# A change to a kernel

A Trainium2 kernel in raw Bass. Each change is traced through the code before it is run; then its result is given, and at the end why.

## The inputs

From the reference program:

~~~python
D_MODEL = 1024
BATCH = 1
SEQ = 256
DEPTH = 1
PLE_DIM = 256
MOBA_HEADS = 8
MOBA_HEAD_DIM = D_MODEL // 16
MOBA_WIDTH = MOBA_HEADS * MOBA_HEAD_DIM
MOBA_BLOCK = 256
MOBA_TOPK = 3
MOBA_Q_CHUNK = 64
RET_HEADS = 4
RET_HEAD_DIM = D_MODEL // 8
RET_WIDTH = RET_HEADS * RET_HEAD_DIM
RET_CHUNK = 256
MIX_WIDTH = MOBA_WIDTH + RET_WIDTH
IN_PROJ_WIDTH = 3 * MOBA_WIDTH + 4 * RET_WIDTH
SEQ_PAD_MULTIPLE = 256
D_FF = 2816
CONV_WIDTH = 3
RMS_EPS = 1e-6
GN_EPS = 1e-5
CHUNK = 64
EPS = 1e-6
ROPE_THETA = 10000.0
A_HEADS = 8
A_DK = 64
A_DV = 64
CONV_K = 4
B_HEADS = 8
B_KV_HEADS = 2
B_HD = 64
IDX_HEADS = 8
IDX_HD = 64
TOPK_MAX = 256
N_GROUPS = 4
EXPERTS_PER_GROUP = 4
N_EXPERTS = N_GROUPS * EXPERTS_PER_GROUP
TOPK_IN_GROUP = 2
D_EXPERT = 256
A_QK_W = A_HEADS * A_DK
A_V_W = A_HEADS * A_DV
B_Q_W = B_HEADS * B_HD
B_KV_W = B_KV_HEADS * B_HD
CONV_W = 2 * A_QK_W + A_V_W
D_IN = sum(n for _, n in IN_SPLITS)
_drawn_inputs = setup_inputs
def setup_inputs(seed=0):
    out = dict(first_inputs(seed))
    for name, value in second_inputs(seed + 1).items():
        if name != "x":
            out[name + "_2"] = value
    return out
def setup_inputs(seed=0):
    import zlib
    import numpy as np
    out = dict(_drawn_inputs(seed))
    spreads = {}
    factors = {'ret_norm': 3.156,
     'conv_b': 2.995,
     'ple_norm': 20.898,
     'b_gate_2': 8.0,
     'a_norm_g_2': 13.444,
     'b_router_group_2': 40.295,
     'b_router_expert_2': 20.314,
     'final_norm_g_2': 8.005,
     'norm2_g_2': 3.646}
    for name, (base, spread) in spreads.items():
        noise = np.random.default_rng([zlib.crc32(name.encode()), seed]).standard_normal(out[name].shape)
        drawn = base * np.exp(spread * noise) if base else spread * noise
        out[name] = jnp.asarray(drawn.astype(out[name].dtype))
    for name, factor in factors.items():
        out[name] = (out[name] * factor).astype(out[name].dtype)
    return out
~~~

## The kernel

This version passes the check below. Parts that the changes do not touch are left out, as marked.

~~~python
from contextlib import ExitStack
import numpy as np
import concourse.bass as bass
from concourse import mybir
from concourse.alu_op_type import AluOpType as ALU
F32 = mybir.dt.float32
F32R = mybir.dt.float32r
I32 = mybir.dt.int32
ACT = mybir.ActivationFunctionType
AX_X = mybir.AxisListType.X
P = 128
S = 256
NT = S // P
D = 1024
KD = D // P
HD = 64
# ... lines 17 to 21 left out
CHUNK = 64
# ... lines 23 to 27 left out
RMS_EPS = 1e-6
GN_EPS = 1e-5
# ... lines 30 to 57 left out
EXPERT_TILES = [(t, i) for t in range(TILES) for i in range(GROUP_EXPERTS) if t or i >= DENSE]
SLOT_ORDER = [(0, q) for q in range(4)]
# ... lines 60 to 134 left out
DELTA_SCALAR = {"decay": 2, "begin": 0, "scores": 0, "square": 1, "fourth": 1, "eighth": 1, "inverse": 0, "far": 1,
# ... lines 136 to 139 left out
    first, second = [("decay", 0), ("begin", 0)], [("decay", 1), ("begin", 1)]
# ... lines 141 to 145 left out
def delta_count(table, slots):
    short = sum(step in slots for step in (("old", 3), ("new", 3)))
    return sum(table[kind] for kind, _ in slots) - (short if table is DELTA_VECTOR else 0)
# ... lines 149 to 152 left out
HEAD_TICK = 19
DELTA_SLOTS = delta_slots()
# ... lines 155 to 168 left out
CON, CON_N = columns(("ident", P), ("rotate", P), ("head_sum", P), ("tri", P), ("upper", P), ("tri_c", CHUNK),
                     ("upper_c", CHUNK), ("near_c", CHUNK), ("near_tc", CHUNK), ("far_c", CHUNK), ("ident_c", CHUNK), ("key_limit", P), ("chunk_ones", P), ("prior", N_EXPERTS), ("dist", S), ("decay", RET_HEADS * S))
CON_KEPT = CON["dist"].start
# ... lines 172 to 200 left out
def shape_constants():
# ... lines 202 to 222 left out
    near = row // 16 == column // 16
# ... lines 224 to 233 left out
def program(nc, weights, smalls, x_in, p_in, vec_in, rows, con_in, slot_in, sel_in, pos_in, out):
    ctx = ExitStack()
    with ctx:
        made = {}
        def sem(name):
            if name not in made:
                made[name] = ctx.enter_context(nc.semaphore(name))
            return made[name]
# ... lines 242 to 262 left out
        tok3 = tok[:, :].rearrange("p (t n) -> p t n", t=NT)
        vec = sb("vec", VEC_N)
        row = sb("row", ROW_N)
        con = sb("con", CON_KEPT)
        stat = sb("stat", 160)
# ... lines 268 to 277 left out
        agg = stat[:, 112:128].rearrange("p (g s) -> p g s", s=2)
        bank = [ctx.enter_context(nc.psum_tensor(f"bank{i}", [P, 512], F32)) for i in range(8)]
# ... lines 280 to 293 left out
        (conv, act, ple, _, norm_row) = carve(1536, 2 * 512, 2 * 512, NT * D, NT * 512, D)
        conv = conv.rearrange("p (b f s) -> p b f s", b=2, s=S)
# ... lines 296 to 300 left out
        (aq, ak, av, az, gates) = carve(1536, 1024, 1024, 1024, 1024, 2 * KD * S)
        aq, ak, av, gates = (a.rearrange("p (f s) -> p f s", s=S) for a in (aq, ak, av, gates))
        az = az.rearrange("p (t n) -> p t n", t=NT)
# ... lines 304 to 319 left out
        delta = [[half_stream(t, g) for g in range(2)] for t in range(NT)]
# ... lines 321 to 327 left out
        for of, at, name in ((g_upper, 0, "g_upper_first"), (g_tri, 4 * PLE_CHUNKS * S, "g_tri_first")):
# ... lines 329 to 345 left out
        root_rows = root_row.unsqueeze(1).broadcast_to([P, 2, S])
# ... lines 347 to 383 left out
        logits, keys, first, second, masked = (routes(64 * i, NT * n) for i, n in enumerate((20, 16, 16, 16, 16)))
        group_one, group_exp, second_exp = routes(320, 8), routes(328, 8), route[:, 336:338]
        group_max, group_sum, best_key, top, top2, w_first, w_second = (route[:, 340 + 2 * i:342 + 2 * i] for i in range(7))
        def bank_part(i, at, c):
            return bank[i][:, at:at + 4 * c].rearrange("p (m c) -> p m c", c=c)
# ... lines 389 to 400 left out
        def _(sp):
# ... lines 402 to 441 left out
            sp.dma_start(out[0:P, :], tok3[:, 0, :]).then_inc(sem("stored"), 16)
# ... lines 443 to 457 left out
        def _(act_e):
# ... lines 459 to 468 left out
            def hi(q, base=0):
                n = base + q
                if isinstance(n, int) and n >= N_QUARTERS:
                    slot_hi_quarter(n - N_QUARTERS)
                    return
                act_e.wait_ge(sem(f"half_loaded{q % RING // 2}"), (base // RING + q // RING + 1) * 16)
                if not isinstance(n, int) or n >= RING:
                    act_e.wait_ge(sem("quarter_done"), n - (RING - 1))
                nc.scalar.activation(w_hi[:, ring(q)], raw[:, ring(q)], ACT.Copy).then_inc(sem("hi_done"), 1)
# ... lines 478 to 489 left out
            def second_squares():
# ... lines 491 to 495 left out
                nc.scalar.activation(stat[:, 2:4], stat[:, 0:2], ACT.Sqrt, bias=eps[:, 0:1]).then_inc(sem("norm_rooted"), 1)
# ... lines 497 to 510 left out
            def exp(n):
                p = moba_p[:, n % 2 * 384:(n % 2 + 1) * 384]
                for t, part in ((0, p[:, 0:P]), (1, p[:, P:384])):
                    act_e.wait_ge(sem("negated_ready"), 2 * n + t + 1)
                    i = 2 * (n % HEADS) + t
                    nc.scalar.activation(part, part, ACT.Exp, bias=stat[:, 32 + i:33 + i], scale=-1.0,
                                         accum_out=stat[:, 48 + i:49 + i]).then_inc(sem("p_ready"), 1)
# ... lines 518 to 528 left out
            hi(0)
            norm_hi(0, "attn_norm", range(2, 6))
            hi(1)
            norm_hi(0, "attn_norm", (6, 7))
            for q in range(2, LEAD):
                hi(q)
# ... lines 535 to 541 stand in the diff
                if 1 <= tick <= HEADS:
                    p_turned_copy(tick - 1)
                hi(q + LEAD)
                if 0 <= tick < HEADS:
                    exp(tick)
            def mix_hi(k, n, gain=None):
                act_e.wait_ge(sem("mix_turned"), n // 2 + 1)
                src = bank[4 + k // 2][:, (k % 2) * S:(k % 2 + 1) * S]
                nc.scalar.activation(g_hi[:, k, :], src, ACT.Copy, scale=1.0 if gain is None else gain)\
# ... lines 551 to 553 left out
            for t in range(NT):
                act_e.wait_ge(sem("quarter_done"), 4 * B_RG + 4)
                act_e.wait_ge(sem("roots_halved"), 1)
                nc.scalar.activation(rg_tanh[:, t, :], pair(6)[t][:, :], ACT.Tanh, scale=stat[:, 24 + t:25 + t])\
                    .then_inc(sem("rg_tanh_ready"), 1)
            for q in range(4 * B_WOUT, 4 * B_WOUT + 3):
                hi(q + LEAD)
            prepare_root()
            act_e.wait_ge(sem("other_sums"), 1)
            nc.scalar.activation(stat[:, 128:136], agg[:, :, 1], ACT.Sqrt, bias=eps[:, 1:2]).then_inc(sem("other_roots"), 1)
            for k in range(4, 8):
                mix_hi(k, k, v("ret_norm", k - 4))
            for q in range(4 * B_WOUT + 3, 4 * B_FFN - 1):
                hi(q + LEAD)
            norm_hi(1, "ffn_norm", range(4))
            hi(4 * B_FFN - 1 + LEAD)
            prepare_root()
            norm_hi(1, "ffn_norm", range(4, KD))
            act_e.wait_ge(sem("pair_free1"), 8)
# ... lines 573 to 575 left out
            def conv_first(b, i, n_up, f):
                for j in range(2):
                    act_e.wait_ge(sem("root_applied"), n_up * 2 + 1)
                    nc.scalar.activation(conv[:, i, j, :], pair_u[i][0][:, j * S:(j + 1) * S], ACT.Identity,
                                         bias=fvec("conv_b", f + j), scale=fvec("conv_w", (f + j) * 3 + 2))\
                        .then_inc(sem("conv_first"), 1)
            def fvec(name, i):
                return vec[:, bass.ds(i + VEC[name].start, 1)]
# ... lines 584 to 590 stand in the diff
            def ffn_up(i, q0, base, n_up, f):
                for q in range(4):
                    hi(q0 + q + LEAD, base)
                    if q == 1:
# ... lines 595 to 597 left out
            def ffn_step(base, n, f):
                ffn_up(0, 0, base, n, f)
                ffn_up(1, 4, base, n + 1, f + 2)
                for q in range(8, 12):
                    hi(q + LEAD, base)
# ... lines 603 to 607 left out
            for q in range(4 * B_PLE_DOWN, 4 * B_PLE_GATE):
                hi(q + LEAD)
# ... lines 610 to 612 left out
            hi(4 * B_PLE_GATE + LEAD)
            act_e.wait_ge(sem("x_summed"), 4)
            second_squares()
            def ple_tanh(c, t):
# ... lines 617 to 619 left out
                    act_e.wait_ge(sem("tile_ready"), 2 * TILE_NORMS.index(3) + 1)
# ... lines 621 to 623 left out
                nc.scalar.activation(gate, gate, ACT.Tanh, scale=stat[:, 26 + t:27 + t]).then_inc(sem("ple_tanh_ready"), 1)
            def gained_squares(c, t):
                act_e.wait_ge(sem("gained"), NT * c + t + 1)
                of = slice(c * 512, (c + 1) * 512)
                nc.scalar.activation(gain_squares[:, t, of], ple3[:, t, of], ACT.Square, scale=D ** -0.5,
                                     accum_out=tile_stat[:, t, 2 + c:3 + c]).then_inc(sem("tile_squares"), 1)
            def plain_squares(c, t):
                of = slice(c * 512, (c + 1) * 512)
                nc.scalar.activation(tok3[:, t, of], pair(22 + c)[t][:, :], ACT.Square, scale=D ** -0.5,
                                     accum_out=tile_stat[:, t, c:c + 1]).then_inc(sem(f"pair_free{c}"), 1)
# ... lines 634 to 637 left out
            for q in range(1, 4):
                hi(first + q)
# ... lines 640 to 642 left out
            for q in range(4, 6):
                hi(first + q)
            for t in range(NT):
                gained_squares(0, t)
# ... lines 647 to 655 stand in the diff
            norm_hi_tile(3, "norm1", 0, range(4))
# ... lines 657 to 664 stand in the diff
            norm_hi_tile(3, "norm1", 1, range(KD))
            for q in range(10, 12):
                hi(first + q)
            for t in range(NT):
                act_e.wait_ge(sem("quarter_done"), 4 * B_AZ + 4)
                nc.scalar.activation(tok3[:, t, 512:D], pair(24)[t][:, :], ACT.Tanh, scale=0.5).then_inc(sem("az_tanh_ready"), 1)
# ... lines 671 to 705 left out
            def delta_stage(n, stage, t, g):
                d, first = delta[t][g], 4 + 2 * g
                def copy(dst, src):
                    nc.scalar.copy(dst, src).then_inc(sem(f"delta_scalar{g}"), 1)
                if DELTA_SCALAR[stage]:
                    act_e.wait_ge(sem(f"delta_ready{g}"), n + 1)
                if stage == "square":
                    copy(d["square"], bank_part(first, 0, CHUNK))
                elif stage == "fourth":
                    copy(d["near"], bank_part(first, 0, CHUNK))
                elif stage == "eighth":
                    copy(d["square"], bank_part(first, 0, CHUNK))
                elif stage == "far":
                    copy(d["pair"], bank_part(first + 1, 0, P))
                elif stage == "solve":
                    own = slice(HD * g, HD * g + HD)
                    copy(w_t[t][own, :, :], bank_part(first, 0, P)[own, :, :])
            def delta_step(n, kind, t):
# ... lines 724 to 732 stand in the diff
                        delta_stage(n, kind, t, g)
            def root():
                act_e.wait_ge(sem("square_sums"), 1)
                act_e.wait_ge(sem("constants_made"), 3)
                sums = bank[4][:, 0:32].rearrange("p (t n) -> p t n", t=NT)
                for i in range(2):
                    of = slice(8 * i, 8 * i + 8)
                    nc.scalar.activation(roots[:, :, of], sums[:, :, of], ACT.Sqrt, scale=(float(HD), 1.0)[i],
# ... lines 741 to 743 left out
            for q in range(4 * B_IQ, 4 * B_WOUT2):
                tick = q - 4 * B_IQ
                if tick == 2:
# ... lines 747 to 749 left out
                    nc.scalar.activation(rate[:, :], row[:, ROW["a_log"]], ACT.Exp)
                    nc.scalar.activation(soft_b[:, :, :], soft_b[:, :, :], ACT.Exp).then_inc(sem("soft_made"), 1)
                    act_e.wait_ge(sem("soft_made"), 1)
                    nc.scalar.activation(soft_b[:, :, :], soft_b[:, :, :], ACT.Ln, bias=1.0).then_inc(sem("soft_made"), 1)
                if tick == 5:
                    act_e.wait_ge(sem("small_ready"), 2)
                    nc.scalar.activation(exp_g[:, :, :], bank[5][:, 0:NT * 24].rearrange("p (t n) -> p t n", t=NT), ACT.Exp)\
# ... lines 757 to 763 left out
                if tick in (16, 20, 24):
                    n = (tick - 16) // 4
                    conv2_first(n, (aq, ak, av)[n])
                if tick == 4 * (B_PROJ - B_IQ) + 2:
                    prepare_root()
                    act_e.wait_ge(sem("other_sums"), 2)
# ... lines 770 to 774 left out
                pairs = tick - HEAD_TICK
# ... lines 776 to 813 left out
            act_e.wait_ge(sem("pair_free1"), 40)
# ... lines 815 to 817 left out
            for t in range(NT):
                act_e.wait_ge(sem("x_normed"), NT * len(NORMED) + t + 1)
                nc.scalar.activation(tok_hi[t], tok3[:, t, :], ACT.Copy).then_inc(sem("tok_hi_done"), 1)
# ... lines 821 to 824 left out
            nc.scalar.activation(group_exp, group_exp, ACT.Exp).then_inc(sem("choice_exp"), 1)
            act_e.wait_ge(sem("choice_in_ready"), 2)
            nc.scalar.activation(second_exp, second_exp, ACT.Exp).then_inc(sem("choice_exp"), 1)
            for q in range(4, 8):
                hi(first + q + LEAD)
            for i in range(DENSE):
                act_e.wait_ge(sem("expert_gate_scaled"), i + 1)
                nc.scalar.activation(e_act[:, i, :], pair_u[i][0][:, :], ACT.Silu).then_inc(sem(f"pair_free{1 - i}"), 1)
# ... lines 833 to 878 left out
            for c in range(2):
                for t in range(NT):
                    act_e.wait_ge(sem("x_summed"), 8 + NT * c + t + 1)
                    of = slice(c * 512, (c + 1) * 512)
# ... lines 883 to 890 left out
            act_e.dma_start(out[P:2 * P, :], tok3[:, 1, :]).then_inc(sem("stored"), 16)
        @block.tensor
        def _(pe):
# ... lines 894 to 1087 left out
            for n, (c, f) in enumerate(WOUT_ORDER):
# ... lines 1089 to 1093 left out
                pe.wait_ge(sem("mix_lo_done"), 2 * f + 2)
# ... lines 1095 to 1136 left out
                        pe.wait_ge(sem("pair_free1"), n + 10)
# ... lines 1138 to 1165 left out
                    ins.then_inc(sem("tile_ready"), 1)
# ... lines 1167 to 1176 left out
            def small_project(norm, at, n, done, small_rows):
# ... lines 1178 to 1187 left out
                ins.then_inc(sem(done), 1)
# ... lines 1189 to 1226 left out
            def second_beside(tick):
# ... lines 1228 to 1235 left out
                pairs = tick - HEAD_TICK
# ... lines 1237 to 1254 left out
            def second_middle(tick):
# ... lines 1256 to 1260 left out
                if tick == HEAD_TICK + HEAD_PAIRS + 2:
                    for g in range(2):
                        pe.wait_ge(sem(f"delta_scalar{g}"), delta_count(DELTA_SCALAR, DELTA_SLOTS[:1]))
# ... lines 1264 to 1286 left out
            def spread_roots(i):
# ... lines 1288 to 1290 left out
                for f in range(2):
                    for t in range(NT):
                        of = roots_wide[i // 2][:, t, (4 * (i % 2) + 2 * f) * HD:(4 * (i % 2) + 2 * f + 2) * HD]
                        ins = mm(bank[4 + i % 2][:, f * S + t * P:f * S + (t + 1) * P], of, ident, start=True, stop=True)
                ins.then_inc(sem("roots_spread"), 1)
            def delta_await(n, groups):
                for g in groups:
                    pe.wait_ge(sem(f"delta_scalar{g}"), delta_count(DELTA_SCALAR, DELTA_SLOTS[:n]))
                    pe.wait_ge(sem(f"delta_vector{g}"), delta_count(DELTA_VECTOR, DELTA_SLOTS[:n]))
# ... lines 1300 to 1315 left out
            def delta_stage(n, stage, t, g):
# ... lines 1317 to 1319 left out
                if stage == "scores":
                    pe.wait_ge(sem("mix_lo_done"), 12)
# ... lines 1322 to 1422 left out
            for i in range(2):
                for f in range(4):
                    q = 4 * (B_PROJ + i) + f
                    second_beside(q - 4 * B_IQ)
                    if i == 1 and f == 0:
                        pe.wait_ge(sem("o_gated"), NT)
# ... lines 1429 to 1432 left out
                    if f == 0:
                        pe.wait_ge(sem("mix_lo_done"), 12 + 4 * i)
# ... lines 1435 to 1511 left out
            pe.wait_ge(sem("pair_free1"), 42)
# ... lines 1513 to 1604 left out
            last, s = len(SLOT_ORDER) - 2, len(EXPERT_TILES) - 1
            pe.wait_ge(sem("slot_lo_done"), split_count(last + 2))
            pe.wait_ge(sem("slot_act_lo"), 2 * s + 2)
            for c in range(2):
                for k in range(2):
                    ins = three(y_banks(GROUPS)[c][:, :], [x[:, c * 512:(c + 1) * 512] for x in quarter(N_QUARTERS + last + k)],
# ... lines 1611 to 1620 left out
        def _(dve):
            V = nc.vector
            chain = [0]
            def link(ins):
                chain[0] += 1
                ins.then_inc(sem("vector_link"), 1)
                dve.wait_ge(sem("vector_link"), chain[0])
            def rsqrt(y, root, v_, done=None, count=1):
                link(V.reciprocal(y, root))
                link(V.tensor_tensor(root, y, y, ALU.mult))
                link(V.scalar_tensor_tensor(root, root, -0.5, v_, ALU.mult, ALU.mult))
                ins = V.scalar_tensor_tensor(y, root, 1.5, y, ALU.add, ALU.mult)
                if done:
                    ins.then_inc(sem(done), 1)
# ... lines 1635 to 1640 stand in the diff
                norm.count += 1
                for squares in ("first_squares", "second_squares"):
                    dve.wait_ge(sem(squares), norm.count)
                link(V.tensor_scalar(stat[:, 6:8], stat[:, 0:2], RMS_EPS, None, ALU.add))
                dve.wait_ge(sem("norm_rooted"), norm.count)
                rsqrt(stat[:, 4:6], stat[:, 2:4], stat[:, 6:8])
                if n is not None:
                    for t in range(NT):
                        V.tensor_scalar(tok3[:, t, :], x3[:, t, :], stat[:, 4 + t:5 + t], None, ALU.mult)\
                            .then_inc(sem("x_normed"), 1)
            norm.count = 0
            def widen_root():
                for t in range(NT):
                    V.tensor_copy(root_wide[:, t, :], stat[:, 4 + t:5 + t].broadcast_to([P, P])).then_inc(sem("root_widened"), 1)
# ... lines 1655 to 1665 left out
            def store_scaled(b, u, dst):
                for i in range(2):
                    dve.wait_ge(sem("quarter_done"), 4 * b + 4)
                    V.tensor_tensor(dst[:, 2 * i:2 * i + 2, :], pair(u)[i][:, :].rearrange("p (f s) -> p f s", s=S), root_rows,
                                    ALU.mult).then_inc(sem(f"pair_free{u % 2}"), 1)
            def store_tokens(b, u, dst):
                for t in range(NT):
                    dve.wait_ge(sem("quarter_done"), 4 * b + 4)
                    V.tensor_scalar(dst[:, t, :], pair(u)[t][:, :], stat[:, 4 + t:5 + t], None, ALU.mult)\
                        .then_inc(sem(f"pair_free{u % 2}"), 1)
            def norm_lo_tile(n, gain, t, ks):
                of = slice(t * P, (t + 1) * P)
# ... lines 1678 to 1684 left out
            def negate(n, mask):
# ... lines 1686 to 1689 left out
                for t, part in ((0, slice(0, P)), (1, slice(P, 384))):
                    i = 2 * (n % HEADS) + t
                    V.tensor_tensor_reduce(p[:, part], bank[4 + n % 2][:, part], mask(t), -HD ** -0.5, 3e38,
                                           ALU.add, ALU.min, stat[:, 32 + i:33 + i]).then_inc(sem("negated_ready"), 1)
            def store_head(n, at):
# ... lines 1695 to 1697 left out
                for t in range(NT):
                    V.tensor_scalar(tok3[:, t, at:at + HD], bank[6 + n % 2][:, 384 + HD * t:448 + HD * t],
                                    stat[:, 48 + i + t:49 + i + t], None, ALU.mult).then_inc(sem("head_stored"), 1)
# ... lines 1701 to 1709 left out
            V.memset(eps[:, 1:2], GN_EPS).then_inc(sem("constants_made"), 1)
# ... lines 1711 to 1713 left out
            V.tensor_scalar(stat[:, 24:26], stat[:, 4:6], 0.5, None, ALU.mult).then_inc(sem("roots_halved"), 1)
# ... lines 1715 to 1742 left out
            V.memset(root_bias[:, 1:2], 4 * RMS_EPS).then_inc(sem("constants_made"), 1)
# ... lines 1744 to 1761 left out
            def mix_lo(k, n, gain=None):
                dve.wait_ge(sem("mix_hi_done"), n // 2 * 2 + 2)
                src, hi_ = bank[4 + k // 2][:, (k % 2) * S:(k % 2 + 1) * S], g_hi[:, k, :].bitcast(F32)
                if gain is None:
# ... lines 1766 to 1768 left out
                ins.then_inc(sem("mix_lo_done"), 1)
# ... lines 1770 to 1775 left out
            bn = stat[:, 64:112].rearrange("p (g s) -> p g s", s=6)
# ... lines 1777 to 1781 left out
            for g in range(8):
                dve.wait_ge(sem("bn_stats"), g + 1)
                ins = V.bn_aggr(agg[:, g, :], bn[:, g, :])
                if g < 7:
# ... lines 1786 to 1794 stand in the diff
                ins = V.tensor_scalar(tok3[:, t, 512 + h * P:512 + (h + 1) * P], o, agg[:, g, 0:1],
                                      stat[:, 136 + g:137 + g], ALU.subtract, ALU.mult)
            link(ins)
            dve.wait_ge(sem("pair_free0"), 8)
            for t in range(NT):
                V.scalar_tensor_tensor(tok3[:, t, 512:D], tok3[:, t, 512:D], stat[:, 24 + t:25 + t], rg[:, t, :], ALU.mult, ALU.mult)\
# ... lines 1801 to 1803 left out
            def add_pair(done, u, c):
                for t in range(NT):
                    dve.wait_ge(sem("quarter_done"), done)
# ... lines 1807 to 1811 left out
            dve.wait_ge(sem("pair_free1"), 8)
            dve.wait_ge(sem("pair_free0"), 10)
            norm()
            widen_root()
            store_root_row(1, 4)
            def fvec(name, i):
                return vec[:, bass.ds(i + VEC[name].start, 1)]
# ... lines 1819 to 1826 stand in the diff
                    for j in range(2):
                        if back == 1:
                            dve.wait_ge(sem("conv_first"), n_up * 2 + 2)
                        c, u = conv[:, i, j, back:S], pair_u[i][0][:, j * S:(j + 1) * S - back]
                        ins = V.scalar_tensor_tensor(c, u, fvec("conv_w", (f + j) * 3 + 2 - back), c, ALU.mult, ALU.add)
                        if back == 1:
                            ins.then_inc(sem("conv_step"), 1)
# ... lines 1834 to 1840 stand in the diff
                    .then_inc(sem(f"pair_free{1 - i}"), 1)
                dve.wait_ge(sem("act_hi_done"), n_up + 1)
                V.tensor_tensor(g_lo[:, 2 * i:2 * i + 2, :], act[:, i, :].rearrange("p (f s) -> p f s", s=S),
                                g_hi[:, 2 * i:2 * i + 2, :].bitcast(F32), ALU.subtract).then_inc(sem("act_lo_done"), 1)
# ... lines 1845 to 1867 left out
            V.tensor_scalar(stat[:, 26:28], stat[:, 4:6], 0.5, None, ALU.mult).then_inc(sem("roots_halved"), 1)
            def ple_add(c, t, between=lambda: None):
                of = slice(c * 512, (c + 1) * 512)
                gate = pair(22 + c)[t][:, :]
                dve.wait_ge(sem("ple_tanh_ready"), NT * c + t + 1)
                link(V.scalar_tensor_tensor(gate, gate, 1.0, ple3[:, t, of], ALU.add, ALU.mult))
                between()
                link(V.scalar_tensor_tensor(gate, gate, 0.5, x3[:, t, of], ALU.mult, ALU.add))
                V.tensor_tensor(ple3[:, t, of], gate, norm_row[:, of], ALU.mult).then_inc(sem("gained"), 1)
            def double_norm(t):
# ... lines 1878 to 1887 left out
                V.tensor_scalar(tok3[:, t, :], ple3[:, t, :], x[:, 10:11], None, ALU.mult).then_inc(sem("x_normed"), 1)
# ... lines 1889 to 1904 left out
            def spread(column, n):
                return column.unsqueeze(2).broadcast_to([column.shape[0], column.shape[1], n])
            def each_of(a, n):
                return a.unsqueeze(1).broadcast_to([a.shape[0], n, a.shape[1]])
# ... lines 1909 to 1924 left out
            V.tensor_tensor(decay_g, decay_g, each_of(rate[:, :], NT), ALU.mult).then_inc(sem("small_made"), 1)
            def rope(r):
# ... lines 1927 to 1932 left out
                V.tensor_tensor(turned, turned, each_of(sin, n), ALU.mult).then_inc(sem("rope_added"), 1)
                V.tensor_tensor(x, plain, each_of(cos, n), ALU.mult).then_inc(sem(f"pair_free{u % 2}"), 1)
# ... lines 1935 to 1937 left out
            def conv2(n, dst):
                u = 28 + n
                dve.wait_ge(sem("conv2_first"), 4 * n + 4)
                for back in (1, 2, 3):
                    for f in range(4):
                        if back > 1:
                            dve.wait_ge(sem("conv2_step"), 8 * n + 4 * (back - 2) + f + 1)
                        c = dst[:, f, back:S]
                        src = pair(u)[f // 2][:, f % 2 * S:(f % 2 + 1) * S - back]
                        ins = V.scalar_tensor_tensor(c, src, v("conv_w2", (4 * n + f) * 4 + 3 - back), c, ALU.mult, ALU.add)
                        if back < 3:
                            ins.then_inc(sem("conv2_step"), 1)
                        elif f % 2:
                            ins.then_inc(sem(f"pair_free{u % 2}"), 1)
# ... lines 1952 to 1997 left out
            def delta_masks(t):
                dve.wait_ge(sem("small_made"), 3)
                for dst, mask in ((g_upper[t], "upper_c"), (g_tri[t], "tri_c")):
                    V.tensor_tensor(dst, each_of(con[:, CON[mask]], HEADS), spread(decay_g[:, t, :], CHUNK), ALU.mult)\
# ... lines 2002 to 2012 left out
            conv2(0, aq)
            silu2(0, aq)
            dve.wait_ge(sem("masks_ready"), NT)
            def widen_roots():
                dve.wait_ge(sem("rooted"), 3)
                V.tensor_scalar(beta_half, beta_root, 0.5, None, ALU.mult).then_inc(sem("beta_half_ready"), 1)
                link(V.reciprocal(roots, roots))
# ... lines 2020 to 2029 left out
            for pairs in range(HEAD_PAIRS + 2):
                if pairs == HEAD_PAIRS + 1:
                    widen_roots()
                for n in (2 * pairs - 4, 2 * pairs - 3):
                    if n >= 0:
                        store_head(HEADS + n, 512 + HD * n)
                for n in (2 * pairs, 2 * pairs + 1):
                    if n < HEADS:
# ... lines 2038 to 2046 stand in the diff
                    V.tensor_tensor(d["far"], d["near"], each_of(con[:, CON["far_c"]], 4), ALU.mult).then_inc(done, 1)
                    V.tensor_tensor(d["qk_t"], d["near_t"], each_of(con[:, CON["tri_c"]], 4), ALU.mult).then_inc(done, 1)
                    V.tensor_tensor(d["near"], d["near"], each_of(con[:, CON["near_c"]], 4), ALU.mult).then_inc(done, 1)
                    V.tensor_tensor(d["near_t"], d["near_t"], each_of(con[:, CON["near_tc"]], 4), ALU.mult)\
                        .then_inc(done, 1)
            def delta_begin(n, t):
# ... lines 2053 to 2056 left out
                V.tensor_tensor(r_sb[t][:, :, 0:HD], val, spread(beta_half[:, t, :], HD), ALU.mult)\
                    .then_inc(sem("delta_vector0"), 1)
                dve.wait_ge(sem("delta_ready1"), n + 1)
                V.tensor_tensor(r_sb[t][:, :, HD:P], k, spread(exp_g[:, t, 0:8], HD), ALU.mult)\
                    .then_inc(sem("delta_vector1"), 1)
                for g in range(2):
                    V.tensor_tensor(k_dec[t][:, g::2, :], k[:, g::2, :], spread(exp_g[:, t, 8 + g:16:2], HD), ALU.mult)\
                        .then_inc(sem(f"delta_vector{g}"), 1)
            def delta_stage(n, stage, t, g):
                d, b = delta[t][g], 5 + 2 * g
                low, high, whole = bank_part(b, 0, CHUNK), bank_part(b, S, CHUNK), bank_part(b, 0, P)
                fourth_t, inverse_t = d["pair"][:, :, 0:CHUNK], d["pair"][:, :, CHUNK:P]
                dve.wait_ge(sem(f"delta_ready{g}"), n + 1)
                def made(ins):
                    ins.then_inc(sem(f"delta_vector{g}"), 1)
                if stage == "scores":
                    made(V.tensor_tensor(d["near"], low, d["near"], ALU.mult))
                    made(V.tensor_tensor(d["near_t"], low, d["near_t"], ALU.mult))
                    made(V.tensor_tensor(d["far"], low, d["far"], ALU.mult))
                    made(V.tensor_tensor(d["qk_t"], high, d["qk_t"], ALU.mult))
                elif stage == "square":
                    made(V.tensor_copy(fourth_t, low))
                    made(V.tensor_tensor(inverse_t, each_of(con[:, CON["ident_c"]], 4), d["near_t"], ALU.subtract))
                elif stage == "fourth":
                    made(V.tensor_copy(fourth_t, whole[:, :, 0:CHUNK]))
                    made(V.tensor_tensor(inverse_t, whole[:, :, CHUNK:P], inverse_t, ALU.add))
# ... lines 2083 to 2088 left out
                elif stage in ("second", "third"):
                    made(V.tensor_tensor(d["square" if stage == "second" else "far"], each_of(con[:, CON["ident_c"]], 4), low,
# ... lines 2091 to 2095 left out
            def old_state(n, c):
                t, rows = c // 2, chunk_rows(c)
                for g in range(2):
                    own, done = slice(HD * g, HD * g + HD), sem(f"delta_vector{g}")
                    dve.wait_ge(sem(f"delta_ready{g}"), n + 1)
                    cross = bank[4 + 2 * g]
                    V.tensor_tensor(four(v_new[rows, g, :]), delta[t][g]["u"][rows, :, :], four(cross[rows, 0:S]),
                                    ALU.subtract).then_inc(done, 1)
                    V.tensor_tensor(four(o_tmp[rows, g, :]), four(cross[rows, S:512]), spread(exp_g[rows, t, g:8:2], HD),
                                    ALU.mult).then_inc(done, 1)
                    if c < 3:
                        x = four(state[own, 0:S])
                        last = spread(exp_g[own, t, 16 + 4 * (c % 2):20 + 4 * (c % 2)], HD)
                        V.tensor_tensor(x, x, last, ALU.mult).then_inc(done, 1)
            def new_state(n, c):
                t, rows = c // 2, chunk_rows(c)
                for g in range(2):
# ... lines 2113 to 2115 left out
                    if c == 0:
                        V.tensor_copy(x, fresh).then_inc(sem(f"delta_vector{g}"), 1)
                    elif c < 3:
                        V.tensor_tensor(x, x, fresh, ALU.add).then_inc(sem(f"delta_vector{g}"), 1)
                for g in range(2):
                    o = tok3[rows, t, 0:512].rearrange("p (m two c) -> p m two c", two=2, c=HD)[:, :, g, :]
                    inside = four(bank[5 + 2 * g][rows, 0:S])
                    if c == 0:
                        ins = V.tensor_copy(o, inside)
# ... lines 2125 to 2133 stand in the diff
            silu2(2, av)
            for k in range(4, 8):
                mix_lo(k, 4 + k)
            delta_begin(1, 0)
            delta_masks(1)
            for n, (kind, of) in enumerate(DELTA_SLOTS):
                if n < 2:
                    continue
                if kind == "decay":
                    delta_decay(n, of)
                elif kind == "begin":
                    delta_begin(n, of)
                elif kind == "old":
                    old_state(n, of)
                elif kind == "new":
                    new_state(n, of)
                else:
                    for g in range(2):
                        delta_stage(n, kind, of, g)
            def project(i, f):
                u = 35 + 2 * i + f // 2
                dve.wait_ge(sem("quarter_done"), 4 * (B_PROJ + i) + f + 1)
                at = 8 * (1 - i) + 2 * f
                x = gates[:, at:at + 2, :]
                V.scalar_tensor_tensor(x, x, 1.0, pair(u)[f % 2][:, :].rearrange("p (f s) -> p f s", s=S),
                                       ALU.add, ALU.mult).then_inc(sem(f"pair_free{u % 2}"), 1)
                if i:
                    dve.wait_ge(sem(f"pair_free{u % 2}"), 2 * (u // 2) + f % 2 + 1)
                    V.tensor_tensor(x, x, gates[:, 8 + 2 * f:10 + 2 * f, :], ALU.add).then_inc(sem("merged"), 1)
            for g in range(2):
                dve.wait_ge(sem(f"delta_vector{g}"), delta_count(DELTA_VECTOR, DELTA_SLOTS))
            sq_o = o_squares.rearrange("p (t n) -> p t n", t=NT)
            for t in range(NT):
                ins = V.tensor_tensor(sq_o[:, t, :], tok3[:, t, 0:512], tok3[:, t, 0:512], ALU.mult)
# ... lines 2168 to 2193 stand in the diff
            dve.wait_ge(sem("pair_free1"), 40)
            dve.wait_ge(sem("pair_free0"), 42)
            norm()
            store_small_rows(2, 20, logit_rows)
            widen_root()
            for t in range(NT):
                V.tensor_scalar(tok3[:, t, :], x3[:, t, :], stat[:, 4 + t:5 + t], None, ALU.mult).then_inc(sem("x_normed"), 1)
            dve.wait_ge(sem("logits_ready"), 1)
            for t in range(NT):
                ins = V.scalar_tensor_tensor(logits[:, t, :], bank[4][:, t * 20:(t + 1) * 20], stat[:, 4 + t:5 + t],
# ... lines 2204 to 2206 left out
            prior = con[:, CON["prior"]]
            link(V.tensor_reduce(group_max, glog, AX_X, ALU.max))
            def first_best(one, x, largest):
                n = x.shape[2]
                k = keys[:, :, 0:n]
                link(V.tensor_tensor(k, x, spread(largest, n), ALU.is_equal))
                link(V.tensor_tensor(k, k, each_of(prior[:, 0:n], NT), ALU.mult))
                link(V.tensor_reduce(best_key, k, AX_X, ALU.max))
                ins = V.tensor_tensor(one, k, spread(best_key, n), ALU.is_equal)
                link(ins)
            first_best(group_one, glog, group_max)
            V.tensor_tensor(group_exp, glog, spread(group_max, 4), ALU.subtract).then_inc(sem("choice_in_ready"), 1)
            link(V.tensor_scalar(many_of, group_one, -1.0, BIG, ALU.add, ALU.mult))
            sem_group = sem("group_ready")
            for t in range(NT):
                ins = V.tensor_tensor(masked[:, t, :].rearrange("p (g e) -> p g e", e=4),
                                      elog[:, t, :].rearrange("p (g e) -> p g e", e=4), spread(many_of[:, t, :], 4), ALU.add)
            ins.then_inc(sem_group, 1)
            dve.wait_ge(sem_group, 1)
            for t in range(NT):
                dve.wait_ge(sem("tok_hi_done"), t + 1)
                dve.wait_ge(sem("norm_turned"), 20)
                V.tensor_tensor(tok_lo[t], tok3[:, t, :], tok_hi[t].bitcast(F32), ALU.subtract).then_inc(sem("tok_lo_done"), 1)
# ... lines 2230 to 2248 left out
            def scale_expert_gate(i):
                dve.wait_ge(sem("quarter_done"), 4 * (B_MOE + i) + 2)
                u = pair_u[i][0][:, :].rearrange("p (f s) -> p f s", s=S)
                V.tensor_tensor(u, u, root_rows, ALU.mult).then_inc(sem("expert_gate_scaled"), 1)
# ... lines 2253 to 2290 left out
            for i in range(DENSE):
                dve.wait_ge(sem(f"pair_free{1 - i}"), 42 + 2 * i)
                x = e_act[:, i, :].rearrange("p (f s) -> p f s", s=S)
                V.tensor_tensor(x, x, each_of(bank[2][:, i * S:(i + 1) * S], 2), ALU.mult).then_inc(sem("expert_act_ready"), 1)
# ... lines 2295 to 2360 left out
            def final_gain(t, c):
                dve.wait_ge(sem("x_summed"), 8 + NT * c + t + 1)
                of = slice(c * 512, (c + 1) * 512)
# ... lines 2364 to 2378 left out
            V.tensor_scalar(tok3[:, 0, :], tok3[:, 0, :], final_stat[:, 4, 0:1], None, ALU.mult).then_inc(sem("final_made"), 1)
# ... lines 2380 to 2411 left out
~~~

## The check

Each version is built for the chip and then run in the instruction-level simulator with its race detector on. The run must end, and the outputs must be finite and agree with the reference within bounds. A version can fail by a data race, a semaphore race, a deadlock, NaN or inf, wrong values, a read of memory that it has not written, or a refusal by the build. The simulator fills memory that was never written with NaN and refuses most reads of bytes that still belong to an earlier tile. The race detector takes semaphore waits and drains, with what follows from them, as order. Queue order serves between TensorE's matmuls and transposes, except in the row-tile case below; on another engine it does not order a compute instruction's write after an earlier compute instruction's read, whatever the distance. It also counts as data races, when nothing orders them, two engines on one PSUM bank and 32-partition quadrant, reads included; two matmuls from different row tiles of one tiling mode into one bank and quadrant; and two Pool instructions in which different Q7 cores both read or both write the same 16 partitions, the cores being counted from each operand's start partition. A wait on an engine's compute instruction covers its earlier compute instructions. Most reads of SBUF or PSUM bytes last written under another tensor's name are refused, padding included.

## Change 1, to the kernel above

~~~diff
--- before.py
+++ after.py
@@ -535,7 +535,7 @@
             load_constants()
             for q in range(4 * B_WOUT):
                 tick = q - 4 * B_RQ
-                if q == 8:
+                if q == 11:
                     act_e.wait_ge(sem("angles_ready"), 2)
                     nc.scalar.activation(cos, angle, ACT.Sin)
                     nc.scalar.activation(sin, turns, ACT.Sin).then_inc(sem("rope_tables"), 1)
@@ -584,7 +584,7 @@
             pair_u = [pair(1), pair(0)]
             def gelu(i, n_up):
                 act_e.wait_ge(sem(f"pair_free{1 - i}"), n_up - i + 9 + 2 * i)
-                nc.scalar.activation(act[:, i, :], conv[:, i, :, :], ACT.Gelu_apprx_tanh).then_inc(sem("gelu_done"), 1)
+                nc.scalar.activation(pair_u[i][0][:, :], conv[:, i, :, :], ACT.Gelu_apprx_tanh).then_inc(sem("gelu_done"), 1)
             def act_hi(i, n_up):
                 act_e.wait_ge(sem(f"pair_free{1 - i}"), n_up - i + 10 + 2 * i)
                 nc.scalar.copy(g_hi[:, 2 * i:2 * i + 2, :], act[:, i, :]).then_inc(sem("act_hi_done"), 1)
@@ -647,9 +647,9 @@
                 plain_squares(0, t)
             ple_tanh(1, 0)
             prepare_root()
+            plain_squares(1, 0)
+            gained_squares(1, 0)
             hi(first + 6)
-            gained_squares(1, 0)
-            plain_squares(1, 0)
             double_root(0)
             prepare_tanh()
             ple_tanh(1, 1)
@@ -657,8 +657,8 @@
             hi(first + 7)
             norm_hi_tile(3, "norm1", 0, range(4, KD))
             prepare_root()
+            plain_squares(1, 1)
             gained_squares(1, 1)
-            plain_squares(1, 1)
             double_root(1)
             for q in range(8, 10):
                 hi(first + q)
@@ -724,9 +724,10 @@
                 if kind == "decay":
                     for g in range(2):
                         act_e.wait_ge(sem(f"delta_ready{g}"), n + 1)
-                    for g in range(2):
-                        for b, name in ((6, "near"), (7, "near_t")):
-                            nc.scalar.activation(delta[t][g][name], bank_part(b, S * g, CHUNK), ACT.Exp)\
+                    for b, name in ((6, "near"), (7, "near_t")):
+                        for g in range(2):
+                            of = bank_part(b, S * g, CHUNK)
+                            nc.scalar.activation(of if t else delta[t][g][name], of, ACT.Exp)\
                                 .then_inc(sem(f"delta_scalar{g}"), 1)
                 elif kind in STAGES:
                     for g in range(2):
@@ -1635,6 +1636,11 @@
                     dve.wait_ge(sem(done), count)
                 else:
                     link(ins)
+            def rsqrt_in(y, root, v_, last=None):
+                link(V.reciprocal(y, root))
+                link(V.tensor_tensor(v_, v_, y, ALU.mult))
+                link(V.scalar_tensor_tensor(v_, v_, -0.5, y, ALU.mult, ALU.mult))
+                link(V.scalar_tensor_tensor(y if last is None else last, v_, 1.5, y, ALU.add, ALU.mult))
             def norm(n=None):
                 V.tensor_tensor_reduce(tok3[:, 0, :], x3[:, 0, :], x3[:, 0, :], 1.0 / D, 0.0, ALU.mult, ALU.add,
                                        stat[:, 0:1]).then_inc(sem("first_squares"), 1)
@@ -1786,9 +1792,10 @@
                     ins.then_inc(sem("bn_aggr"), 1)
             ins.then_inc(sem("other_sums"), 1)
             dve.wait_ge(sem("other_sums"), 1)
-            link(V.tensor_scalar(stat[:, 144:152], agg[:, :, 1], GN_EPS, None, ALU.add))
+            dve.wait_ge(sem("mix_lo_done"), 4)
+            link(V.tensor_scalar(bank[4][:, 0:8], agg[:, :, 1], GN_EPS, None, ALU.add))
             dve.wait_ge(sem("other_roots"), 1)
-            rsqrt(stat[:, 136:144], stat[:, 128:136], stat[:, 144:152])
+            rsqrt_in(stat[:, 136:144], stat[:, 128:136], bank[4][:, 0:8])
             for g in range(8):
                 h, t = g // 2, g % 2
                 o = bank[6 + h // 2][:, h % 2 * S + t * P:h % 2 * S + (t + 1) * P]
@@ -1819,8 +1826,8 @@
             pair_u = [pair(1), pair(0)]
             def ffn_up(b, i, n_up, f):
                 dve.wait_ge(sem("quarter_done"), b + 2)
-                u = pair_u[i][0][:, :].rearrange("p (f s) -> p f s", s=S)
-                V.tensor_tensor(u, u, root_rows, ALU.mult).then_inc(sem("root_applied"), 1)
+                u_ = pair_u[i][0][:, :].rearrange("p (f s) -> p f s", s=S)
+                V.tensor_tensor(u_, u_, root_rows, ALU.mult).then_inc(sem("root_applied"), 1)
                 for back in (1, 2):
                     if back == 2:
                         dve.wait_ge(sem("conv_step"), n_up * 2 + 2)
@@ -1834,7 +1841,7 @@
                 ins.then_inc(sem(f"pair_free{1 - i}"), 1)
                 dve.wait_ge(sem("gelu_done"), n_up + 1)
                 x = act[:, i, :].rearrange("p (f s) -> p f s", s=S)
-                V.tensor_tensor(x, x, root_rows, ALU.mult).then_inc(sem("root_applied"), 1)
+                V.tensor_tensor(x, u_, root_rows, ALU.mult).then_inc(sem("root_applied"), 1)
                 dve.wait_ge(sem("root_applied"), n_up * 2 + 2)
                 dve.wait_ge(sem("quarter_done"), b + 4)
                 V.tensor_tensor(act[:, i, :], act[:, i, :], pair_u[i][1][:, :], ALU.mult)\
@@ -2038,9 +2045,19 @@
                         negate(HEADS + n, lambda t: masks[:, t, 0:(t + 1) * P])
                 if pairs == 1:
                     conv2(1, ak)
-                if pairs == 3:
+                if pairs == 4:
                     silu2(1, ak)
+            def second_decay(n, t):
+                for b in (6, 7):
+                    for g in range(2):
+                        dve.wait_ge(sem(f"delta_scalar{g}"), delta_count(DELTA_SCALAR, DELTA_SLOTS[:n + 1]) + b - 7)
+                    for g in range(2):
+                        d, done, of = delta[t][g], sem(f"delta_vector{g}"), bank_part(b, S * g, CHUNK)
+                        for name, mask in ((("far", "far_c"), ("near", "near_c")), (("qk_t", "tri_c"), ("near_t", "near_tc")))[b - 6]:
+                            V.tensor_tensor(d[name], of, each_of(con[:, CON[mask]], 4), ALU.mult).then_inc(done, 1)
             def delta_decay(n, t):
+                if t:
+                    return second_decay(n, t)
                 for g in range(2):
                     d, done = delta[t][g], sem(f"delta_vector{g}")
                     dve.wait_ge(sem(f"delta_scalar{g}"), delta_count(DELTA_SCALAR, DELTA_SLOTS[:n + 1]))
@@ -2125,9 +2142,9 @@
                     else:
                         ins = V.tensor_tensor(o, inside, four(o_tmp[rows, g, :]), ALU.add)
                     ins.then_inc(sem(f"delta_vector{g}"), 1)
+            conv2(2, av)
             norm_qk(2, 1)
             norm_qk(3, 2)
-            conv2(2, av)
             delta_decay(0, 0)
             norm_qk(0, 3)
             norm_qk(1, 4)
@@ -2168,26 +2185,33 @@
             link(ins)
             V.tensor_reduce(stat[:, 64:80], o_squares.rearrange("p (g c) -> p g c", c=HD), AX_X, ALU.add)\
                 .then_inc(sem("other_sums"), 1)
+            dve.wait_ge(sem("other_sums"), 2)
+            o_sums, o_roots = bank[6][:, 0:16], bank[6][:, 16:32]
+            link(V.tensor_scalar(o_sums, stat[:, 64:80], 1.0 / HD, RMS_EPS, ALU.mult, ALU.add))
+            for t in range(NT):
+                ins = V.scalar_tensor_tensor(tok3[:, t, 0:512], tok3[:, t, 0:512], 0.5, az[:, t, :], ALU.mult, ALU.mult)
+            link(ins)
             dve.wait_ge(sem("other_roots"), 2)
-            link(V.tensor_scalar(stat[:, 64:80], stat[:, 64:80], 1.0 / HD, RMS_EPS, ALU.mult, ALU.add))
-            rsqrt(stat[:, 80:96], stat[:, 96:112], stat[:, 64:80])
+            rsqrt_in(stat[:, 80:96], stat[:, 96:112], o_sums, o_roots)
             for t in range(NT):
                 o = tok3[:, t, 0:512].rearrange("p (h c) -> p h c", c=HD)
-                ins = V.tensor_tensor(o, o, spread(stat[:, 80 + 8 * t:88 + 8 * t], HD), ALU.mult)
-            link(ins)
-            for t in range(NT):
-                V.scalar_tensor_tensor(tok3[:, t, 0:512], tok3[:, t, 0:512], 0.5, az[:, t, :], ALU.mult, ALU.mult)\
-                    .then_inc(sem("o_gated"), 1)
+                V.tensor_tensor(o, o, spread(o_roots[:, 8 * t:8 * t + 8], HD), ALU.mult).then_inc(sem("o_gated"), 1)
+            for f in range(2):
+                project(0, f)
             for k in range(4):
                 mix_lo(k, 12 + k, v("a_norm"))
-            for i in range(2):
-                for f in range(4):
-                    project(i, f)
-            for f in range(4):
+            for f in range(2, 4):
+                project(0, f)
+            def merged_low(f):
                 dve.wait_ge(sem("merged_hi_done"), f + 1)
                 V.scalar_tensor_tensor(h_lo[:, 2 * f:2 * f + 2, :], gates[:, 2 * f:2 * f + 2, :], 0.5,
                                        h_hi[:, 2 * f:2 * f + 2, :].bitcast(F32), ALU.mult, ALU.subtract)\
                     .then_inc(sem("merged_lo_done"), 1)
+            for f in range(4):
+                project(1, f)
+                if f:
+                    merged_low(f - 1)
+            merged_low(3)
             for c in range(2):
                 add_pair(4 * B_WOUT2 + WOUT2_ORDER.index((c, 3)) + 1, 39 + c, c)
                 norm_lo(4, "norm2", range(4 * c, 4 * c + 4))
~~~

### Trace

1. Inventory, in diff order.
 - Sin tables: `q == 8` becomes `q == 11` (`cos`, `sin`, `rope_tables`).
 - `gelu` writes `pair_u[i][0]` (PSUM) instead of `act[:, i, :]`.
 - `plain_squares(1, 0)` moves ahead of `gained_squares(1, 0)` and `hi(first + 6)`; `plain_squares(1, 1)` moves ahead of `gained_squares(1, 1)`. Banks `pair(23)[t]`, buffer `tok3`, semaphores `gained` and `pair_free1`.
 - Decay on ScalarE: order by bank 6 then 7; for t=1 the Exp stays in PSUM.
 - `rsqrt_in` is new; it is used with `bank[4][:, 0:8]`, and later with `bank[6][:, 0:32]`.
 - FFN on VectorE: `u` renamed `u_`; the root multiply reads `u_`, writes `act`.
 - `silu2(1, ak)` at pairs 4; `second_decay` is new; `conv2(2, av)` is earlier.
 - Output gating: `az` first, then the roots; `project`, `mix_lo` and the low parts are reordered.

2. Sin at q 11. ScalarE now issues `hi(8+LEAD)` to `hi(10+LEAD)` first. Each may wait `quarter_done` at n-(RING-1). Could VectorE hold a pair until `rope_tables`? The printed `rope(r)` frees a pair after using `cos`, but its block numbers, RING and LEAD are in left-out lines. Nothing printed shows a cycle, so this stays open as a minor risk.

3. `gelu` into PSUM. The wait is `pair_free{1-i}` at n_up-i+9+2i: 9 for (i=0, n_up=0), 11 for (1,1), 11 for (0,2). That increment sits on VectorE's last conv step, behind its wait for `conv_first`, and a wait on an engine's compute instruction covers its earlier compute instructions, so conv's reads of `pair_u[i][0]` are over. VectorE then waits `gelu_done` n_up+1 and reads `u_`. The loop's inner `u` no longer collides, because the outer name is `u_`. The output is a 4-byte dtype, legal for ScalarE in PSUM. Could TensorE refill the bank after the first `pair_free` increment? The weight quarters run up 0, up 1, down in each step (`for q in range(8, 12)`), and the down part consumes `g_lo`, which VectorE makes after the `u_` read; TensorE's own waits are left out. `act` as a VectorE output follows the previous `act_hi` read through `act_hi_done`. No fault is shown.

4. The squares, ScalarE queue before the change: `ple_tanh(1, 0)`, `prepare_root()`, `hi(first + 6)`, `gained_squares(1, 0)`, `plain_squares(1, 0)`. The first of the squares opens with `act_e.wait_ge(sem("gained"), NT * c + t + 1)`, which is 3 for (1,0). `plain_squares` has two statements: `of = slice(...)` and the activation on `pair(22 + c)[t]`. It holds no wait. Its order after VectorE came wholly from the wait in `gained_squares` just before it.

5. After the change the queue is `ple_tanh(1, 0)`, `prepare_root()`, `plain_squares(1, 0)`. What does VectorE do to `pair(23)[0]` then? `ple_add(1, 0)` waits `ple_tanh_ready` at 2*1+0+1 = 3, the increment made by that same `ple_tanh`. It then writes `gate` with `link(V.scalar_tensor_tensor(gate, gate, 1.0, ple3[:, t, of], ...))`, writes it again with 0.5 and `x3`, reads it for `ple3 = gate * norm_row`, and increments `gained` to 3. All three accesses start only once ScalarE has passed the tanh, which is when `plain_squares(1, 0)` is about to read the bank.

6. Does any earlier wait cover it? The previous `gained` wait is in `gained_squares(0, 1)`: value 2, belonging to `ple_add(0, 1)`. That says nothing of `ple_add(1, 0)`, which cannot write gate before tanh number 3. `prepare_root()` is the only call in between; its body is left out. It is called without arguments at many sites, among them before `other_sums` in the first layer, so no printed line gives it a wait on `gained` 3. `hi(first + 6)` now follows the read, and its quarter wait would not name this data either.

7. Consequence. ScalarE's read of `pair(23)[0]` is unordered against two VectorE writes and one read, on the same bank and quadrants. The Trainium skill's PSUM page states that two engines on one bank and quadrant at once collide, reads included. ScalarE's read may also see the tanh itself rather than the updated residual, so `tile_stat[:, 0, 1]` would be wrong too. The `pair_free1` increment rides on this read and can also be early.

8. The second place, `plain_squares(1, 1)`, follows `norm_hi_tile(3, "norm1", 0, ...)` and `prepare_root()`. The norm work presumably waits for tile 0, but `ple_add` offers a `between` hook between its two gate writes, so tile 0's normalisation need not follow the last write to `pair(23)[1]`. `gained` 4 is again waited for only afterwards. The same fault shape appears, subject to the left-out call.

9. `rsqrt_in`: y = 1/root, v·y, then -0.5·v·y, then (v+1.5)·y. This is the same Newton step as before. Each VectorE instruction has one PSUM tensor, within the one-PSUM-input rule. `bank[4]` is taken after `mix_lo_done` 4, whose fourth `mix_lo` follows `mix_hi_done` for the bank's readers. For `bank[6]`, all `delta_vector` counts are waited on first; later TensorE use is left out.

10. `second_decay`: per g ScalarE adds two increments, bank 6 then bank 7. The threshold is count-1 for b=6 and count for b=7, for both g, before VectorE touches that bank. VectorE makes four increments per g, as in `delta_decay`. The counts agree.

11. `silu2` at pairs 4 still lies in `range(HEAD_PAIRS + 2)` if HEAD_PAIRS is 4, from eight heads. `conv2(2, av)` waits `conv2_first` 12, made from tick 24. In the gating, `az` times 0.5 is linked before the root multiply, and `o_gated` still gets NT increments. `project(0, 0..1)` ahead of `mix_lo` and `merged_low(f-1)` after `project(1, f)` keep each wait's producer; the TensorE order is left out.

12. Weighing: the unguarded PSUM read in steps 5 to 7 is missing its order on every schedule, independent of timing, whereas step 2 is only a possibility. Wrong sums would come later than the detector's report. The forecast is a data race between ScalarE's `plain_squares(1, 0)` and VectorE's `ple_add(1, 0)` on `pair(23)[0]`.

Verdict before the run: it fails with a data race (chance of passing: 5 in 100).

### Result

The version failed with a data race.

~~~text
RaceCondition: Single-core race (core 0)
READ(bank2) without proper synchronization with prior op WRITE(bank2) which is Activation instruction #247, but this READ is only synchronized with Activation instructions through #240.
Prior Instruction I-937 : ACT Activation wait:S[tile_ready]>=1 out=[dt.float32@bank2_set:[[512, 128], [1, 512]]] in=[dt.float32@bank2_set:[[512, 128], [1, 512]], 0, dt.float32@stat_set+26:[[160, 128], [1, 1]], 0] func=ActivationFunctionType.Tanh  update:S[ple_tanh_ready]++1
Current Instruction I-940 : ACT Activation out=[dt.float32@tok_set+512:[[2048, 128], [1, 512]], dt.float32@stat_set+33:[[160, 128], [1, 1]]] in=[dt.float32@bank2_set:[[512, 128], [1, 512]], 0, 0.03125, 0] func=ActivationFunctionType.Square  update:S[pair_free1]++1
~~~

## Trying a fix

Step 6 of the trace found it. I-940 is `plain_squares(1, 0)`; the write of bank2 it lacks order after is `ple_tanh(1, 0)`, #247, covered only through #240. `plain_squares` needs its own `gained` wait, which mends `plain_squares(1, 1)` too and keeps the new order.

~~~diff
--- before.py
+++ after.py
@@ -629,4 +629,5 @@
                                      accum_out=tile_stat[:, t, 2 + c:3 + c]).then_inc(sem("tile_squares"), 1)
             def plain_squares(c, t):
+                act_e.wait_ge(sem("gained"), NT * c + t + 1)
                 of = slice(c * 512, (c + 1) * 512)
                 nc.scalar.activation(tok3[:, t, of], pair(22 + c)[t][:, :], ACT.Square, scale=D ** -0.5,
~~~

The wait for `gained` 3 or 4 follows both gate writes and the gate read of `ple_add`, and through its `ple_tanh_ready` wait the tanh as well. The producer needs that earlier tanh and nothing that ScalarE issues behind the new wait, so no cycle arises. Waits already passed for c = 0 add nothing. The remaining risk is the left-out `double_root`, which must now cover `gained_squares` as the last of the squares, and the later delta and gating reorderings that the run had not reached. Chance of passing: 77 in 100.

The patched version passed the check.

The pass confirms that a `gained` wait inside `plain_squares` orders both moved calls, and that `double_root` and the later reorderings hold under this check; the patched version was not run on a chip. The patch cures the fault and keeps the change whole. It gives up only a Square running before `ple_add` ends, which was never sound. For c=0 the wait repeats the one that `gained_squares(0, t)` just passed.

## Why change 1 failed

The rule, from the message, is that queue position on ScalarE does not order a read after its own engine's write. Before the change, `gained_squares(1, 0)` stood first with its wait for `gained` 3. VectorE makes that increment at the end of `ple_add(1, 0)`, after waiting `ple_tanh_ready` 3, so one wait ordered the Square after the Tanh and after VectorE's writes.

A chip could be harmed (not run): the code lets the Square read bank2 before or while `ple_add(1, 0)` rewrites it, which can give a wrong sum, and the PSUM page says two engines on one bank and quadrant collide with wrong data.

The trace in hindsight. Steps 4 to 6 decided it: the moved read lost the `gained` 3 wait.

Step 12 is false on the reported pair, "ScalarE's `plain_squares(1, 0)` and VectorE's `ple_add(1, 0)`": the message pairs the Square with ScalarE's own Tanh. The VectorE conflict is real, through the same missing wait, but was not the one reported.

Step 9 is false in "Each VectorE instruction has one PSUM tensor": the reciprocals have none, and several read and write PSUM; the limit is one PSUM input.

Step 8's second place, guessed in part from left-out lines, gets the same wait in the patched version, there for `gained` 4; no run tested it alone. The doubts left open in steps 2, 3, 9 and 11 rested on left-out lines; the pass settles them for this simulator.

To carry over. When two calls on one engine swap places, check whether the one now first relied on a wait inside the other; here ScalarE's queue order did not cover the read of a PSUM bank that ScalarE itself and then VectorE had just written.
